# A change to a kernel

A Trainium2 kernel in raw Bass. Each change is traced through the code before it is run; then its result is given, and at the end why.

## The inputs

From the reference program:

~~~python
D_MODEL = 2048
BATCH = 1
SEQ = 256
DEPTH = 1
N_ATT_HEADS = 8
HEAD_DIM = 128
ATT_WIDTH = N_ATT_HEADS * HEAD_DIM
DILATED_PATTERNS = ((128, 1), (512, 4), (2048, 16))
ATT_BLOCK = 128
N_SGU_GROUPS = 8
SGU_WIDTH = 1024
SGU_GROUP_DIM = SGU_WIDTH // N_SGU_GROUPS
SGU_CHUNK = 128
N_BRANCHES = 2
BRANCH_WIDTH = 1024
IN_COLS = 3 * ATT_WIDTH + 2 * SGU_WIDTH + N_BRANCHES * D_MODEL
N_REL_BUCKETS = 32
REL_MAX_DISTANCE = 2048
N_EXPERTS = 16
N_EXPERT_GROUPS = 4
EXPERTS_PER_GROUP = N_EXPERTS // N_EXPERT_GROUPS
TOP_K = 2
D_EXPERT = 1024
DEEPNORM_ALPHA = (2 * DEPTH) ** 0.25
DEEPNORM_BETA = (8 * DEPTH) ** -0.25
LN_EPS = 1e-5
N_MOD = 6
kernel_name = "hybrid_dilated_sgu_grouped_moe_deepnorm"
_drawn_inputs = setup_inputs
def setup_inputs(seed: int = 0) -> dict:
    key = jax.random.key(seed)
    ks = jax.random.split(key, 24)
    nrm = lambda k, shape, s: jax.random.normal(k, shape, jnp.float32) * s
    D, L = D_MODEL, DEPTH
    return {
        'x': nrm(ks[0], (BATCH, SEQ, D), 1.0),
        'c': nrm(ks[1], (BATCH, D), 1.0),
        'rel_bias': nrm(ks[2], (N_REL_BUCKETS, N_ATT_HEADS), 0.5),
        'router_w': nrm(ks[3], (D, N_EXPERTS), D ** -0.5),
        'router_b': nrm(ks[4], (N_EXPERTS,), 0.01),
        'ada_w': nrm(ks[5], (L, D, N_MOD * D), D ** -0.5),
        'ada_b': nrm(ks[6], (L, N_MOD * D), 0.02),
        'w_in': nrm(ks[7], (L, D, IN_COLS), D ** -0.5),
        'sgu_ln_g': 1.0 + nrm(ks[8], (L, SGU_WIDTH), 0.02),
        'sgu_ln_b': nrm(ks[9], (L, SGU_WIDTH), 0.02),
        'sgu_w': nrm(ks[10], (L, N_SGU_GROUPS, SGU_CHUNK, SGU_CHUNK), SGU_CHUNK ** -0.5),
        'sgu_b': 1.0 + nrm(ks[11], (L, N_SGU_GROUPS, SGU_CHUNK), 0.02),
        'w_branch': nrm(ks[12], (L, N_BRANCHES, BRANCH_WIDTH, D), BRANCH_WIDTH ** -0.5),
        'w_out': nrm(ks[13], (L, D, D), DEEPNORM_BETA * D ** -0.5),
        'ln1_g': 1.0 + nrm(ks[14], (L, D), 0.02),
        'ln1_b': nrm(ks[15], (L, D), 0.02),
        'ln2_g': 1.0 + nrm(ks[16], (L, D), 0.02),
        'ln2_b': nrm(ks[17], (L, D), 0.02),
        'exp_w_gate': nrm(ks[18], (L, N_EXPERTS, D, D_EXPERT), D ** -0.5),
        'exp_w_up': nrm(ks[19], (L, N_EXPERTS, D, D_EXPERT), D ** -0.5),
        'exp_w_down': nrm(ks[20], (L, N_EXPERTS, D_EXPERT, D), DEEPNORM_BETA * D_EXPERT ** -0.5),
    }
def setup_inputs(seed=0):
    import zlib
    import numpy as np
    out = dict(_drawn_inputs(seed))
    spreads = {}
    factors = {'router_b': 8.0,
     'sgu_ln_g': 3.626,
     'sgu_ln_b': 8.0,
     'sgu_b': 3.578,
     'ln2_g': 2.903,
     'ln2_b': 2.827}
    for name, (base, spread) in spreads.items():
        noise = np.random.default_rng([zlib.crc32(name.encode()), seed]).standard_normal(out[name].shape)
        drawn = base * np.exp(spread * noise) if base else spread * noise
        out[name] = __import__('jax').numpy.asarray(drawn.astype(out[name].dtype))
    for name, factor in factors.items():
        out[name] = (out[name] * factor).astype(out[name].dtype)
    return out
~~~

## The kernel

This version passes the check below. Parts that the changes do not touch are left out, as marked.

~~~python
from contextlib import ExitStack
import concourse.bass as bass
from concourse import mybir
F32 = mybir.dt.float32
I32 = mybir.dt.int32
ALU = mybir.AluOpType
ACT = mybir.ActivationFunctionType
AX_X = mybir.AxisListType.X
P = 128
D = 2048
T = 256
TT = T // P
# ... lines 13 to 16 left out
NE = 16
# ... lines 18 to 26 left out
SLOT = KC * UW
# ... lines 28 to 72 left out
for _i, (_kind, _j) in list(enumerate(W_UNITS))[BY_ROWS:]:
    for _m in range(4 if _kind == "branch" else 2):
        for _h in range(2):
            SCHEDULE.append(("part", _i, _m, _h))
# ... lines 77 to 91 left out
    return P // (CAP if x == 0 else EXTRA[x][1])
def rounds(x):
    return 4 // strips(x)
def pe_count(x, event):
    a = 2 * rounds(x) + 1
    return {"oneT": a, "h0": a + 1, "t0": a + 2, "h1": a + 3, "t1": a + 4, "y0": a + 5, "s0": a + 6, "y1": a + 7,
            "all": a + 8}[event]
def act_count(x, event):
    a = rounds(x) + 1
    return {"oneT": a, "h0": a + 1, "t0": a + 2, "h1": a + 3, "all": a + 4}[event]
def dve_count(x, event):
    a = 2 * rounds(x) + 1
    return {"tokens": a, "h0": a + 1, "h1": a + 2, "y0": a + 3, "s0": a + 4, "y1": a + 5, "all": a + 6}[event]
SUM_BANKS = (6, 7, 2, 3)
# ... lines 106 to 115 stand in the diff
BANK_JOBS = 2 + 2 * GRP
ADD_JOB = (0, 1, 3, 4, 5, 6, 8, 9)
GATHER_JOB = (7, 2)
def add_job(g, of, q, last):
    return g * BANK_JOBS + 1 + ADD_JOB[2 * of + q] - (last and of == GRP - 1)
def gather_job(g, pair):
    return g * BANK_JOBS + 1 + GATHER_JOB[pair] - (0 if pair else BANK_JOBS) if pair or g else 0
def program(nc, x_tok_d, x_T_d, c_T_d, rel_bias_d, router_w_d, router_b_d, ada_w_d, ada_b_d, ada_bT_d, w_in_d,
            sgu_g_d, sgu_b_d, sgu_wT_d, sgu_bias_d, w_branch_d, w_out_d, ln1_g_d, ln1_b_d, ln2_g_d, ln2_b_d,
            w_up_gate_d, w_down_d, square_d, slots_d, buckets_d, out_d):
    with ExitStack() as ctx:
        def sb(name, cols, dt=F32, parts=P):
            return ctx.enter_context(nc.sbuf_tensor(name, [parts, cols], dt))
        def sem(name):
            return ctx.enter_context(nc.semaphore(name))
        ring = sb("ring", RING * SLOT)
        region_a = sb("region_a", KC * T)
# ... lines 133 to 143 left out
        work = sb("work", 1024)
# ... lines 145 to 156 left out
        router_w = region_g[:, 3840:3840 + KC * NE]
        counts = sb("counts", NE, I32)
        psum = [ctx.enter_context(nc.psum_tensor(f"bank{i}", [P, 512], F32)) for i in range(8)]
        def slot(n):
            return ring[:, (n % RING) * SLOT:(n % RING + 1) * SLOT]
        ident = square[:, 0:P]
        upper = square[:, P:2 * P]
        xmT = region_a[:, :].rearrange("p (k t) -> p k t", t=T)
        acc = region_a[:, :].rearrange("p (a d) -> p a d", a=TT)
# ... lines 166 to 177 left out
        sgu_b = region_x[:, 3072:4096]
        x1 = region_x[:, :].rearrange("p (a d) -> p a d", a=TT)
        gating_bias = work[:, :]
        biased = [work2[:, 0:512], work2[:, 512:1024]]
        ln1g, ln1b = region_e[:, :], region_d[:, :]
        ln2g, ln2b = region_g[:, 0:D], region_g[:, D:2 * D]
        xx = [None] + [t[:, a:a + KC * n].rearrange("p (k s) -> p k s", s=n)
                       for t, a, n in ((region_c, 0, 32), (region_c, 512, 32), (region_c, 1024, 64), (region_d, 0, 64))]
        hot = region_e[:, 0:TT * GRP * CAP].rearrange("p (a e s) -> p a e s", a=TT, e=GRP)
        hotw = region_e[:, 512:768].rearrange("p (a n) -> p a n", a=TT)
        hotx = region_e[:, 768:896].rearrange("p (a s) -> p a s", a=TT)
        hotwx = region_e[:, 896:1152].rearrange("p (a n) -> p a n", a=TT)
        passing = region_e[:, 1152:1664]
        back = [t[:, a:a + T].rearrange("p (a t) -> p a t", a=TT)
                for t, a in [(region_d, 1024 + T * r) for r in range(4)] + [(region_e, 1664)]]
# ... lines 193 to 198 stand in the diff
        tmp = [work[:, 0:512], work[:, 512:1024]]
        prob = [work2[:, 0:384], work2[:, 384:768]]
        ada_rows = sb("ada_rows", 2 * UW)
        back0 = [back[0], ada_rows[:, 0:T].rearrange("p (a t) -> p a t", a=TT)]
        pT = region_g[:, 2048:2048 + 2 * 3 * P]
        pTs = [pT[:, 0:3 * P], pT[:, 3 * P:]]
        ada_row = [ada_rows[:, 0:UW], ada_rows[:, UW:]]
        att_o = small[:, 0:16]
        nmax2 = [att_o[:, 0:2], att_o[:, 2:4]]
        rsum2 = [att_o[:, 4:6], att_o[:, 6:8]]
        rinv = att_o[:, 8:10]
        zstat = small[:, 16:16 + 2 * G * 6].rearrange("p (n s) -> p n s", s=6)
        zmv = small[:, 112:112 + 2 * G * 2].rearrange("p (n s) -> p n s", s=2)
        zrstd = small[:, 144:160]
        lstat = small[:, 160:160 + TT * 24].rearrange("p (a n s) -> p a n s", a=TT, s=6)
        lmv = small[:, 208:212].rearrange("p (a s) -> p a s", s=2)
        lrstd = small[:, 212:214]
        router_b = small[:, 216:232]
        lgT = work[0:NE, 0:T]
# ... lines 218 to 248 left out
        first_out = sem("first_chunk_taken_dve")
# ... lines 250 to 256 left out
        s_ln2 = sem("ln2_loaded")
        s_toed = sem("toeplitz_stored")
        s_toe = sem("toeplitz_loaded")
        s_out = sem("out_stored")
# ... lines 261 to 297 left out
        l_var = sem("ln_var_ready")
        l_std = sem("ln_std_ready")
# ... lines 300 to 308 left out
        mask_ready = sem("mask_ready")
        place_full = sem("place_full")
        routed = sem("routed")
        hot_ready = sem("hot_ready")
        hotw_ready = sem("hotw_ready")
        t_full = sem("turned_full")
        t_taken = sem("turned_taken")
        m_full = [sem(f"bank{b}_full") for b in SUM_BANKS]
        m_taken = [sem(f"bank{b}_taken") for b in SUM_BANKS]
        h_full = sem("h_full")
        h_silu = sem("h_silu")
        hid_ready = sem("hid_ready")
        y_full = sem("y_full")
        y_ready = sem("y_ready")
# ... lines 323 to 329 stand in the diff
            v_part = region_b[:, :] if odd else slot(n)[:, 0:8 * UW]
            z_part = region_d[:, :] if odd else slot(n)[:, 8 * UW:12 * UW]
            return v_part.rearrange("p (u kn) -> p u kn", u=2), z_part.rearrange("p (u kn) -> p u kn", u=1)
        def half_loaded(eng, n, h):
            if n in ODD_ROWS:
                eng.wait_ge(odd_rows[h], 16 * (ODD_ROWS.index(n) + 1))
            else:
                eng.wait_ge(loaded[n % RING][h], 16 * fills(n))
        def e_half_loaded(eng, g, t, h):
            i, use = place_of(t, h), (2 * t + h) // E_PLACES
            before = 0 if i == E_PLACES - 1 else fills(NFRONT + i // 2) - 1
            eng.wait_ge(expert_landed(t, h), g * (16 * uses(i)) + 16 * (before + use + 1))
        def expert_half(t, h):
            i = place_of(t, h)
# ... lines 344 to 362 left out
        def _(sp):
            def first_condition(c):
                cols = slice(c * KC * P, (c + 1) * KC * P)
                for m in (SC1, SH1):
                    sp.dma_start(slot(AT["ada", ADA_UNITS.index((m, 0))])[:, cols], ada_w_d[m * 4][:, cols])\
                      .then_inc(first_ada[c], 16)
            def first_row(c):
                for dst, kind, width in zip(row_parts(AT["rows", 0]), ("v", "z"), (2, 1)):
                    first, cols = IN_COL[kind] // UW, slice(c * UW, (c + 1) * UW)
                    sp.dma_start(dst[:, :, cols], w_in_d[first:first + width, :, cols].rearrange("u p n -> p u n"))\
                      .then_inc(first_rows[c], 16)
            def x_part(r):
                cols = slice(r * 4 * T, (r + 1) * 4 * T)
                sp.dma_start(region_a[:, cols], x_T_d[:, cols]).then_inc(s_xT[r], 16)
            def store_bias_rows():
                sp.wait_ge(s_toer, 1)
                rows = toe_row.rearrange("h (o j) -> h o j", o=1).to_broadcast([H, P, TOE])
                sp.dma_start(toe_dram[:, :, :], rows).then_inc(s_toed, 16)
            def load_bias():
                sp.wait_ge(s_toed, 16)
                blocks = bass.AP(toe_dram[:, :, :].tensor, P - 1, [[TOE - 1, P], [P * TOE, H], [1, T]])
                sp.dma_start(toep, blocks).then_inc(s_toe, 16)
            def load_gating():
                sp.dma_start(sgu_wT[:, :], sgu_wT_d).then_inc(s_sguw, 16)
                sp.dma_start(sgu_g, sgu_g_d.to_broadcast([P, G * P])).then_inc(s_sgubc, 16)
                sp.dma_start(sgu_b, sgu_b_d.to_broadcast([P, G * P])).then_inc(s_sgubc, 16)
                sp.dma_start(gating_bias, sgu_bias_d.to_broadcast([P, G * P])).then_inc(s_sgubc, 16)
            def load_router():
                sp.dma_start(slots[:, :], slots_d).then_inc(s_router, 16)
                sp.dma_start(router_w[:, :], router_w_d).then_inc(s_router, 16)
                sp.dma_start(router_b, router_b_d.to_broadcast([P, NE])).then_inc(s_router, 16)
            def load_unit_half(n, h):
# ... lines 395 to 405 left out
                sp.dma_start(slot(n)[:, half], src[:, half]).then_inc(loaded[n % RING][h], 16)
            after_unit = {BY_ROWS + 1: store_bias_rows, BY_ROWS + 2: load_gating, BY_ROWS + 3: load_bias,
                          BY_ROWS + 4: load_router}
            sp.dma_start(cT[:, :], c_T_d).then_inc(s_c, 16)
# ... lines 410 to 417 left out
            sp.wait_ge(first_mm, 2)
# ... lines 419 to 421 left out
            sp.wait_ge(ada_mm, 2)
            load_unit_half(RING, 1)
            load_unit_half(RING + 1, 1)
            for n, (kind, i) in list(enumerate(STREAM))[RING + 2:]:
                if kind != "rows":
                    unit_used(sp, n - RING)
                if kind == "rows":
                    for part, (dst, kind, width) in enumerate(zip(row_parts(n), ("v", "z"), (2, 1))):
                        if i >= 2:
                            sp.wait_ge(rows_used, 2 * (i - 2) + part + 1)
                        landed = odd_rows[part] if n in ODD_ROWS else loaded[n % RING][part]
                        first = IN_COL[kind] // UW
                        rows = w_in_d[first:first + width, :, i * 4 * UW:(i + 1) * 4 * UW]
                        sp.dma_start(dst, rows.rearrange("u p kn -> p u kn")).then_inc(landed, 16)
# ... lines 436 to 442 left out
            def load_half(g, t, h):
                e, s = expert_at(g, t // E_UNITS), t % E_UNITS
                part = slice(h * SLOT // 2, (h + 1) * SLOT // 2)
                src = w_up_gate_d[bass.ds(e, 1), s, :, part] if s < 4 else w_down_d[bass.ds(e, 1), s - 4, :, part]
                sp.dma_start(expert_half(t, h), src.rearrange("o p n -> p (o n)")).then_inc(expert_landed(t, h), 16)
            def half_multiplied(g, t, h):
                ne, s = g * GRP + t // E_UNITS, t % E_UNITS
                if (s, h) in ((1, 1), (3, 1)):
                    sp.wait_ge(h_full, ne * 2 + (s + 1) // 2)
                elif h == 1 and s >= 4:
                    sp.wait_ge(y_full, ne * 2 + s - 3)
                else:
                    sp.wait_ge(half_used, ne * HALVES + HALF_NO[s, h] + 1)
                sp.sem_inc(slot_freed, 1)
            for t in range(RING):
                unit_used(sp, NFRONT + t - RING)
                for h in range(2):
                    load_half(0, t, h)
            sp.wait_ge(lg_full, TT)
            load_half(0, RING, 0)
            with sp.Fori(0, NE // GRP - 1) as g:
                for i in range(E_PLACES, TURN_HALVES):
                    half_multiplied(g, (i - E_PLACES) // 2, (i - E_PLACES) % 2)
                    load_half(g, i // 2, i % 2)
                for i in (E_PLACES - 1, *range(E_PLACES - 1)):
                    half_multiplied(g, LAST_USE[i] // 2, LAST_USE[i] % 2)
                    load_half(g, GRP * E_UNITS + i // 2, i % 2)
            for i in range(E_PLACES, TURN_HALVES):
                half_multiplied(NE // GRP - 1, (i - E_PLACES) // 2, (i - E_PLACES) % 2)
                load_half(NE // GRP - 1, i // 2, i % 2)
            half_multiplied(NE // GRP - 1, LAST_USE[E_PLACES - 1] // 2, LAST_USE[E_PLACES - 1] % 2)
            sp.dma_start(ln2g, ln2_g_d.to_broadcast([P, D])).then_inc(s_ln2, 16)
            sp.dma_start(ln2b, ln2_b_d.to_broadcast([P, D])).then_inc(s_ln2, 16)
# ... lines 476 to 482 stand in the diff
        def _(pool):
            pool.memset(eps[:, :], EPS).then_inc(s_ones, 1)
            pool.memset(ones[:, :], 1.0).then_inc(s_ones, 1)
            pool.memset(cond_pad[:, :], 0.0).then_inc(s_pad, 1)
            pool.memset(ada_bias[:, :], 0.0).then_inc(s_biaspad, 1)
            pool.wait_ge(s_sguw, 16)
            w3 = sgu_wT[:, :].rearrange("p (g t) -> p g t", g=G)
            pool.affine_select(out=w3, in_=w3, compare_op=ALU.is_ge, fill=0.0, base=0,
                               pattern=[[0, G], [1, P]], channel_multiplier=-1).then_inc(causal, 1)
        def sum_bank(x, a, c):
            spare = psum[4] if x == 4 else psum[EXTRA[x][2]]
            four = (psum[6], psum[7], psum[4] if strips(x) == 4 else psum[5], spare)
            if strips(x) == 4:
                if a is None:
# ... lines 497 to 551 left out
        def pair_due(g, le):
            if le == 1:
                return g, 1
            if le == GRP - 1 and g < NE // GRP - 1:
                return g + 1, 0
            return None
        def expert_pe(pe, mm, g, le, xs):
            ne = g * GRP + le
            last_turn = g == NE // GRP - 1
# ... lines 561 to 584 left out
            def turn(src, blocks=2):
                for b in range(blocks):
                    last = nc.tensor.transpose(psum[5][:, b * P:(b + 1) * P], src[:, b * P:(b + 1) * P], ident)
# ... lines 588 to 592 left out
            def add_up(of, q):
                pe.wait_ge(y_ready, (g * GRP + of) * 2 + 3 + q)
# ... lines 595 to 601 left out
            def turn_weights():
                pe.wait_ge(hotw_ready, ne + 1)
                pe.wait_ge(t_taken, ne * 3 + 1)
                turn(hotw.rearrange("p a n -> p (a n)")).then_inc(t_full, 1)
                pe.wait_ge(t_taken, ne * 3 + 2)
            def extra(sec):
                def run(x):
# ... lines 609 to 629 left out
                    elif sec == "turn":
                        for q in range(R):
# ... lines 632 to 635 left out
                            for i in range(4):
                                last = nc.tensor.transpose(own[:, i * P:(i + 1) * P], passing[:, i * P:(i + 1) * P],
                                                           ident)
# ... lines 639 to 656 left out
                    elif sec == "turn E":
                        pe.wait_ge(xd, d("h1"))
                        pe.wait_ge(t_taken, ne * 3 + 3)
# ... lines 660 to 702 left out
            if len(xs) == 1:
                extra("gather")(1)
                pe.wait_ge(y_ready, ne * 2 + 1)
# ... lines 706 to 709 left out
            elif len(xs) == 2:
                extra("gather")(1)
                pe.wait_ge(y_ready, ne * 2 + 1)
# ... lines 713 to 720 left out
            elif xs:
                pe.wait_ge(y_ready, ne * 2 + 1)
# ... lines 723 to 727 left out
            else:
                pe.wait_ge(y_ready, ne * 2 + 1)
# ... lines 730 to 743 left out
            pe.wait_ge(y_ready, ne * 2 + 2)
# ... lines 745 to 764 left out
            pe.wait_ge(t_taken, ne * 3 + 3)
# ... lines 766 to 785 left out
            pe.wait_ge(t_taken, ne * 3 + 4)
# ... lines 787 to 815 left out
        def _(pe):
            def mm(out, lhsT, rhs, start, stop):
                return nc.tensor.matmul(out, lhsT, rhs, start=start, stop=stop)
            def ada_step(a):
# ... lines 820 to 830 left out
                if m in (G1, G2):
                    last = mm(psum[7][:, :], ones[:, :], src, True, True)
                else:
                    for c in range(4):
                        last = mm(psum[7][:, c:c + 1], src[:, c * P:(c + 1) * P], ones[:, 0:1], True, True)
# ... lines 836 to 864 left out
            def first_step(c):
# ... lines 866 to 869 left out
                if c > 0:
                    pe.wait_ge(first_out, c)
                for half in range(2):
                    last = mm(psum[7][:, half:half + 1], ada_row[c % 2][:, half * P:(half + 1) * P], ones[:, 0:1],
# ... lines 874 to 878 left out
            def first_rows_part(c, jobs):
                wv, wz = row_parts(AT["rows", 0])
                for i, m in jobs:
                    w = wz[:, 0, c * UW:(c + 1) * UW] if i == 2 else wv[:, i, c * UW:(c + 1) * UW]
                    last = mm(psum[job_bank(JOB[i, m])][:, :], xmT[:, c, m * P:(m + 1) * P], w, c == 0, False)
# ... lines 884 to 888 left out
            mm(psum[5][0:H, 0:TOE], rel[:, :], buckets, True, True).then_inc(s_toep, 1)
# ... lines 890 to 909 left out
            for r in range(1, 4):
                half_loaded(pe, AT["rows", r], 0)
                wv, wz = row_parts(AT["rows", r])
                for i in range(BY_ROWS):
                    w = (wz[:, 0, :] if i == 2 else wv[:, i, :]).rearrange("p (k n) -> p k n", k=4)
                    for m in range(TT):
# ... lines 916 to 921 left out
                        for kk in range(4):
                            if i == 0 and m == 0:
                                pe.wait_ge(xm_ready, 4 * r + kk + 1)
                            last = mm(psum[job_bank(JOB[i, m])][:, :], xmT[:, 4 * r + kk, m * P:(m + 1) * P],
# ... lines 926 to 932 left out
            def part(i, m, h):
# ... lines 934 to 950 left out
                if kind == "branch":
                    src = attT if h == 0 else uT
                    for k in range(8):
                        last = mm(bank[:, h * T:(h + 1) * T], w[:, 8 * h + k, m * P:(m + 1) * P], src[:, k, :],
                                  k == 0, k == 7)
                elif by_rows:
                    src = mixT if kind == "out" else xmT
                    for k in range(8 * h, 8 * h + 8):
                        last = mm(bank[:, :], src[:, k, m * P:(m + 1) * P], w[:, k, :], k == 0, k == KC - 1)
                else:
                    c = 2 * m + h
                    for k in range(KC):
                        if c == 0 and k == 8:
                            half_loaded(pe, n, 1)
                        last = mm(bank[:, h * T:(h + 1) * T], w[:, k, c * P:(c + 1) * P], xmT[:, k, :],
# ... lines 966 to 968 left out
            def att(s):
                if s < H:
# ... lines 971 to 974 left out
                    mm(psum[4][:, 0:P], qT[:, s, 0:P], kT[:, s, 0:P], True, True)
                    mm(psum[4][:, P:3 * P], qT[:, s, P:T], kT[:, s, :], True, True).then_inc(sc_full, 1)
                if 1 <= s <= H:
# ... lines 978 to 981 left out
                    for b in range(3):
                        last = nc.tensor.transpose(psum[5][:, b * P:(b + 1) * P], pr[:, b * P:(b + 1) * P], ident)
                    last.then_inc(pt_full, 1)
                if s >= 2:
# ... lines 986 to 990 left out
                    mm(psum[6][:, 0:T], v[:, 0, h * P:(h + 1) * P], ptb[:, 0:T], True, False)
                    mm(psum[6][:, P:T], v[:, 1, h * P:(h + 1) * P], ptb[:, T:3 * P], False, True).then_inc(o_full, 1)
            def mix(m):
# ... lines 994 to 1003 left out
                for q in range(4):
                    grp = 4 * (m % 2) + q
                    out = bank[:, q * P:(q + 1) * P]
                    last = mm(out, zv[:, a, grp * P:(grp + 1) * P], sgu_wT[:, grp * P:(grp + 1) * P], True, True)
                last.then_inc(mix_full, 1)
            def turn_x1(a, m):
# ... lines 1010 to 1012 left out
                for kk in range(4):
                    k = 4 * m + kk
                    last = nc.tensor.transpose(psum[4 + m][:, kk * P:(kk + 1) * P], x1[:, a, k * P:(k + 1) * P], ident)
                last.then_inc(xt_full, 1)
            def logits(a, m):
# ... lines 1018 to 1021 left out
                for k in range(4 * m, 4 * m + 4):
                    last = mm(psum[a][0:NE, 0:P], router_w[:, k * NE:(k + 1) * NE], hmT[:, k, a * P:(a + 1) * P],
# ... lines 1024 to 1026 left out
            for step in SCHEDULE:
                if step == ("part", NW - 1, 1, 1):
                    for m in range(3):
                        turn_x1(0, m)
                if step[0] == "part":
                    part(*step[1:])
# ... lines 1033 to 1049 left out
            for a in range(TT):
                last = nc.tensor.transpose(psum[4][:, a * NE:(a + 1) * NE], lgT[:, a * P:(a + 1) * P], ident[0:NE, 0:NE])
            last.then_inc(lg_turned, 1)
            pe.wait_ge(mask_ready, 1)
            mm(psum[5][:, 0:NE], upper, mask[:, 0:NE], True, True)
            mm(psum[5][:, NE:2 * NE], ones[:, :], mask[:, 0:NE], True, False)
            mm(psum[5][:, NE:2 * NE], upper, mask[:, NE:2 * NE], False, True)
            mm(psum[5][:, 2 * NE:3 * NE], ones[:, :], mask[:, 0:NE], True, False)
            mm(psum[5][:, 2 * NE:3 * NE], ones[:, :], mask[:, NE:2 * NE], False, True).then_inc(place_full, 1)
            pe.wait_ge(routed, 1)
            kinds = [mybir.EngineType.PE]
            pe.addr_align(bass.FETCH_BLOCK_INSTRUCTIONS, offset=LOOP_SLOT, max_nops=0)
            nc.br("pe_experts", engines=kinds)
            with nc.body("pe_experts", valid_engines=kinds):
                asked = []
                large_announced[0] = pe.mark_branch_hint_location()
                gather_pair(pe, 0, 0)
                for g in range(NE // GRP):
                    for le in range(GRP):
                        e = expert_at(g, le)
                        count = pe.value_load(counts[0:1, e:e + 1], min_val=0, max_val=T)
                        here = few_tokens(pe, f"pe{g}_{le}", count, lambda xs: expert_pe(pe, mm, g, le, xs),
                                          large_announced.get(g) if le == 0 else None)
# ... lines 1073 to 1078 stand in the diff
        def take_pair(act, g, pair):
            for b in range(len(SUM_BANKS)):
                act.wait_ge(m_full[b], gather_job(g, pair) + 1)
                for kk in range(4):
                    k = 4 * b + kk
                    ins = act.activation(xe[:, k, pair * P:(pair + 1) * P], psum[SUM_BANKS[b]][:, kk * P:(kk + 1) * P],
                                         ACT.Identity, scale=modcol[:, 2 * KC + k:2 * KC + k + 1],
                                         bias=modcol[:, 3 * KC + k:3 * KC + k + 1])
                ins.then_inc(m_taken[b], 1)
        def expert_act(act, g, le, xs):
            ne = g * GRP + le
            def take_turned(x, j):
                C = strips(x)
                out = hidT[x][:, 4 * j:4 * j + 4, :].rearrange("p (c a) s -> p a c s", c=C)
                return act.activation(out, psum[5][:, 0:4 // C * P].rearrange("p (a c s) -> p a c s", a=4 // C, c=C),
                                      ACT.Copy)
            def extra(sec):
                def run(x):
# ... lines 1097 to 1102 left out
                    if sec == "A":
                        for q in range(rounds(x)):
                            act.wait_ge(xp, ne * pe_count(x, "all") + 2 * q + 1)
                            act.activation(passing, own[:, :], ACT.Copy).then_inc(xa, 1)
                        act.wait_ge(xp, p("oneT"))
                        act.activation(back[x].rearrange("p a t -> p (a t)"), psum[5][:, 0:2 * P], ACT.Copy)\
# ... lines 1109 to 1123 left out
            def take_weights():
                act.wait_ge(t_full, ne * 3 + 1)
                act.activation(back0[le % 2].rearrange("p a t -> p (a t)"), psum[5][:, 0:2 * P], ACT.Copy)\
                   .then_inc(t_taken, 1)
# ... lines 1128 to 1132 left out
            for j, (one, two) in enumerate((("B", "C"), ("D", "E"))):
# ... lines 1134 to 1140 left out
                take_turned(0, j).then_inc(t_taken, 1)
# ... lines 1142 to 1147 left out
        def _(act):
# ... lines 1149 to 1162 left out
            for c in range(4):
# ... lines 1164 to 1169 left out
                ins = act.activation(ada_row[c % 2][:, 0:2 * P], psum[6][:, 0:2 * P], ACT.Copy)
# ... lines 1171 to 1174 left out
                if c == 0:
                    act.wait_ge(s_toep, 1)
                    act.activation(toe_row, psum[5][0:H, 0:TOE], ACT.Copy).then_inc(s_toer, 1)
            for a in range(2, ADA_FIRST):
# ... lines 1179 to 1182 left out
                act.activation(ada_row[a % 2], psum[6][:, :], ACT.Copy).then_inc(ada_acc, 1)
            def evict(i, m):
# ... lines 1185 to 1190 left out
                if kind == "q":
                    ins = act.activation(qT[:, chunk:chunk + 2, :], pair, ACT.Copy)
                elif kind == "k":
                    ins = act.activation(kT[:, chunk:chunk + 2, :], pair, ACT.Copy)
                elif kind == "v":
                    ins = act.activation(v[:, m, j * UW:(j + 1) * UW], src, ACT.Copy)
# ... lines 1197 to 1208 left out
            def ada_take(a):
                m, j = ADA_UNITS[a]
                act.wait_ge(ada_sum, a + 1)
                if m == G1:
                    ins = act.activation(g1b[:, j * UW:(j + 1) * UW], psum[7][:, :], ACT.Copy)
                elif m == G2:
                    c, q = j % 2, j // 2
                    half = slice(64 * c, 64 * c + 64)
                    act.activation(g2x[half, q * UW:(q + 1) * UW], psum[7][half, :], ACT.Copy)
                    for i in range(2):
                        strip = slice(64 * c + 32 * i, 64 * c + 32 * i + 32)
                        ins = act.activation(g2n[strip, q * 256:(q + 1) * 256], psum[7][strip, i * 256:(i + 1) * 256],
                                             ACT.Copy)
                else:
                    col = (2 if m == SC2 else 3) * KC + 4 * j
                    ins = act.activation(modcol[:, col:col + 4], psum[7][:, 0:4], ACT.Copy)
                ins.then_inc(ada_outa, 1)
            def att(s):
# ... lines 1227 to 1233 left out
                if s >= 2:
                    act.wait_ge(o_full, s - 1)
                    act.activation(attT[:, s - 2, :], psum[6][:, 0:T], ACT.Copy).then_inc(o_taken, 1)
# ... lines 1237 to 1239 left out
            for step in SCHEDULE:
                if step[0] == "part" and step[3] == 1 and not by_dve(JOB[step[1], step[2]]):
# ... lines 1242 to 1257 left out
            def root(first, a):
                act.wait_ge(l_var, first + a + 1)
                act.activation(lrstd[:, a:a + 1], lmv[:, a, 1:2], ACT.Sqrt, bias=eps[:, :]).then_inc(l_std, 1)
# ... lines 1261 to 1268 left out
            def copy_logits(a):
                act.wait_ge(lg_full, a + 1)
                act.activation(lgT[:, a * P:(a + 1) * P], psum[a][0:NE, 0:P], ACT.Copy).then_inc(lg_copied, 1)
# ... lines 1272 to 1277 left out
            for m in range(3):
                modulate(1, m)
            copy_logits(1)
            act.wait_ge(lg_sub, 1)
            act.activation(aff, aff, ACT.Exp).then_inc(lg_exp, 1)
            for a in range(TT):
                act.activation(acc[:, a, :], x1[:, a, :], ACT.Copy, scale=ALPHA).then_inc(acc_ready, 1)
            act.wait_ge(routed, 1)
            take_pair(act, 0, 0)
            asked = []
            for g in range(NE // GRP):
                for le in range(GRP):
                    e = expert_at(g, le)
                    count = act.value_load(counts[0:1, e:e + 1], min_val=0, max_val=T)
                    here = few_tokens(act, f"act{g}_{le}", count, lambda xs: expert_act(act, g, le, xs))
# ... lines 1293 to 1298 stand in the diff
        @block.vector
        def _(dve):
            links = [0]
            def link(ins):
                links[0] += 1
                ins.then_inc(link_dve, 1)
                dve.wait_ge(link_dve, links[0])
            link(dve.memset(rel[BUCKETS:BUCKETS + 1, :], 1.0))
            dve.sem_inc(s_relone, 1)
            dve.wait_ge(s_cond, 1)
            def scaled(x, gamma, beta, a, first, done):
                def columns(t, q):
                    return t[..., q * 512:(q + 1) * 512]
                def centred(q):
                    part = columns(x[:, a, :], q)
                    return dve.scalar_tensor_tensor(out=part, in0=part, scalar=lmv[:, a, 0:1], in1=columns(gamma, q),
                                                    op0=ALU.subtract, op1=ALU.mult)
                dve.wait_ge(l_var, first + a + 1)
                centred(0)
                dve.wait_ge(l_std, first + a + 1)
                link(dve.reciprocal(lrstd[:, a:a + 1], lrstd[:, a:a + 1]))
                for q in range(4):
                    part = columns(x[:, a, :], q)
                    dve.scalar_tensor_tensor(out=part, in0=part, scalar=lrstd[:, a:a + 1], in1=columns(beta, q),
                                             op0=ALU.mult, op1=ALU.add).then_inc(done, 1)
                    if q < 3:
                        link(centred(q + 1))
            def ada_take(a):
# ... lines 1327 to 1333 left out
                if m == SH1:
                    dve.wait_ge(ada_out, a + 1)
                    dve.wait_ge(s_xT[j], 16)
                    for k in range(4 * j, 4 * j + 4):
                        dve.tensor_scalar(xmT[:, k, :], xmT[:, k, :], modcol[:, k:k + 1],
                                          modcol[:, KC + k:KC + k + 1], ALU.mult, ALU.add).then_inc(xm_ready, 1)
            def ada_part(a, ks):
# ... lines 1341 to 1347 left out
                if gain and ks[0] == 0:
                    dve.wait_ge(s_bias, 16)
                    link(dve.tensor_scalar(dst, ada_bias[:, :], ident[:, 4 * m + j:4 * m + j + 1], None, ALU.mult))
                w = slot(AT["ada", a]).rearrange("p (k n) -> p k n", n=UW)
                for k in ks:
                    if k == 8:
                        half_loaded(dve, AT["ada", a], 1)
                    if k == 0 and not gain:
                        ins = dve.tensor_scalar(dst, w[:, 0, :], condT[:, 0:1], None, ALU.mult)
                    else:
                        ins = dve.scalar_tensor_tensor(out=dst, in0=w[:, k, :], scalar=condT[:, k:k + 1], in1=dst,
                                                       op0=ALU.mult, op1=ALU.add)
                    if k < KC - 1:
                        link(ins)
# ... lines 1362 to 1366 left out
            for c in range(4):
# ... lines 1368 to 1375 left out
                if c < 3:
                    ins.then_inc(first_out, 1)
                    dve.wait_ge(first_out, c + 1)
# ... lines 1379 to 1382 left out
                dve.tensor_scalar(xmT[:, c, :], xmT[:, c, :], modcol[:, c:c + 1], modcol[:, KC + c:KC + c + 1],
                                  ALU.mult, ALU.add).then_inc(xm_ready, 1)
# ... lines 1385 to 1391 left out
            def att(s):
                if s < H:
# ... lines 1394 to 1399 left out
                    dve.scalar_tensor_tensor(out=pr[:, 0:P], in0=psum[4][:, 0:P], scalar=QSCALE,
                                             in1=toep[:, s, P:T], op0=ALU.mult, op1=ALU.add)
                    ins = dve.scalar_tensor_tensor(out=pr[:, P:3 * P], in0=psum[4][:, P:3 * P], scalar=QSCALE,
                                                   in1=toep[:, s, :], op0=ALU.mult, op1=ALU.add)
# ... lines 1404 to 1413 left out
                if s < H:
                    dve.wait_ge(s_exp, s + 1)
                    link(dve.reciprocal(rinv, rsum2[s % 2]))
                    dve.tensor_scalar(pr[:, 0:P], pr[:, 0:P], rinv[:, 0:1], None, ALU.mult)
                    ins = dve.tensor_scalar(pr[:, P:3 * P], pr[:, P:3 * P], rinv[:, 1:2], None, ALU.mult)
                    ins.then_inc(p_norm, 1)
            def gating_norm():
# ... lines 1421 to 1425 left out
                link(ins)
# ... lines 1427 to 1430 left out
                link(dve.reciprocal(zrstd, zrstd))
                for a in range(TT):
                    for q in range(G):
                        n = a * G + q
                        z = zv[:, a, q * P:(q + 1) * P]
                        ins = dve.tensor_scalar(z, z, zmv[:, n, 0:1], zrstd[:, n:n + 1], ALU.subtract, ALU.mult)
                link(ins)
                for a in range(TT):
                    ins = dve.tensor_tensor(zv[:, a, :], zv[:, a, :], sgu_g, ALU.mult)
                link(ins)
# ... lines 1441 to 1443 left out
            def gated(m):
# ... lines 1445 to 1448 left out
                link(dve.tensor_tensor(mixed, psum[4 + m % 3][:, :], gating_bias[:, half * 512:(half + 1) * 512],
                                       ALU.add))
                dve.tensor_tensor(u, u, mixed.rearrange("p (q t) -> p q t", q=4), ALU.mult).then_inc(mix_taken, 1)
            def evict(i, m):
# ... lines 1453 to 1457 left out
                if kind == "branch":
                    dve.wait_ge(act_emptied, evictions(JOB[i - 1, m // 2]))
                    ins = dve.tensor_tensor(t, bank, gates[:, m, :, :].rearrange("p b t -> p (b t)"), ALU.mult)
# ... lines 1461 to 1463 left out
                else:
# ... lines 1465 to 1467 left out
                    dve.tensor_tensor(t, bank, g1b[:, cols], ALU.mult).then_inc(dve_emptied, 1)
                    dve.wait_ge(dve_emptied, evictions(job))
                    link(dve.scalar_tensor_tensor(out=x1[:, m, cols], in0=x1[:, m, cols], scalar=ALPHA, in1=t,
                                                  op0=ALU.mult, op1=ALU.add))
                    ins = dve.bn_stats(lstat[:, m, j, :], x1[:, m, cols])
                    if j == 3:
                        link(ins)
                        if m == 0:
                            dve.wait_ge(s_ln1, 32)
                        dve.bn_aggr(lmv[:, m, :], lstat[:, m, :, :].rearrange("p n s -> p (n s)")).then_inc(l_var, 1)
                        scaled(x1, ln1g, ln1b, m, 0, x1_ready)
            for step in SCHEDULE:
                if step[0] == "part" and step[3] == 1 and by_dve(JOB[step[1], step[2]]):
# ... lines 1481 to 1489 left out
                elif step == ("ada", len(ADA_UNITS) - 1):
# ... lines 1491 to 1496 left out
                    link(dve.memset(gcmp, 0.0))
# ... lines 1498 to 1500 left out
            for kk in range(4):
                k = KC - 4 + kk
                ins = dve.tensor_scalar(hmT[:, k, P:T], psum[7][:, kk * P:(kk + 1) * P],
                                        modcol[:, 2 * KC + k:2 * KC + k + 1],
                                        modcol[:, 3 * KC + k:3 * KC + k + 1], ALU.mult, ALU.add)
# ... lines 1506 to 1508 left out
            lg = psum[4][:, 0:2 * NE]
            link(dve.tensor_tensor(tiles(aff, NE), tiles(lg, NE),
                                   router_b.rearrange("p (a e) -> p a e", a=1).to_broadcast([P, TT, NE]), ALU.add))
            link(dve.tensor_reduce(gsc[:, 0:TT], tiles(aff, NE), AX_X, ALU.max))
            for a in range(TT):
                ins = dve.tensor_scalar(aff[:, a * NE:(a + 1) * NE], aff[:, a * NE:(a + 1) * NE], gsc[:, a:a + 1],
                                        None, ALU.subtract)
            ins.then_inc(lg_sub, 1)
            dve.wait_ge(lg_exp, 1)
            link(dve.tensor_reduce(gsc[:, 0:TT], tiles(aff, NE), AX_X, ALU.add))
            link(dve.reciprocal(gsc[:, 2:2 + TT], gsc[:, 0:TT]))
            for a in range(TT):
                ins = dve.tensor_scalar(aff[:, a * NE:(a + 1) * NE], aff[:, a * NE:(a + 1) * NE],
                                        gsc[:, 2 + a:3 + a], None, ALU.mult)
            link(ins)
            def ranks(out, val, buf, n):
# ... lines 1525 to 1533 left out
                link(ins)
                link(dve.tensor_reduce(out.rearrange("p (n j) -> p n j", j=4), c.rearrange("p n i j -> p n j i"),
                                       AX_X, ALU.add))
            ranks(rank, aff, cmp_, TT * NG)
            link(dve.tensor_scalar(sel, rank, 1.5, None, ALU.is_lt))
            link(dve.tensor_tensor(best, sel, aff, ALU.mult))
            link(dve.tensor_reduce(gsc, best.rearrange("p (n j) -> p n j", j=4), AX_X, ALU.add))
            ranks(grank, gsc, gcmp, TT)
            link(dve.tensor_scalar(grank, grank, 0.5, None, ALU.is_lt))
            in_best = grank.rearrange("p (n o) -> p n o", o=1).to_broadcast([P, TT * NG, 4])
            dve.tensor_tensor(mask.rearrange("p (n j) -> p n j", j=4), sel.rearrange("p (n j) -> p n j", j=4),
                              in_best, ALU.mult).then_inc(mask_ready, 1)
            link(dve.tensor_tensor(best.rearrange("p (n j) -> p n j", j=4), best.rearrange("p (n j) -> p n j", j=4),
                                   in_best, ALU.mult))
            link(dve.tensor_reduce(gsc[:, 0:TT], tiles(best, NE), AX_X, ALU.add))
            link(dve.reciprocal(gsc[:, 2:2 + TT], gsc[:, 0:TT]))
            for a in range(TT):
                ins = dve.tensor_scalar(wts[:, a * NE:(a + 1) * NE], best[:, a * NE:(a + 1) * NE],
                                        gsc[:, 2 + a:3 + a], None, ALU.mult)
            link(ins)
            dve.wait_ge(place_full, 1)
            link(dve.scalar_tensor_tensor(out=place, in0=psum[5][:, 0:2 * NE], scalar=-FAR, in1=mask,
                                          op0=ALU.add, op1=ALU.mult))
            link(dve.tensor_scalar(place, place, FAR, None, ALU.add))
            dve.tensor_copy(counts[:, :], psum[5][:, 2 * NE:3 * NE]).then_inc(routed, 1)
            dve.wait_ge(routed, 1)
            dve.wait_ge(acc_ready, TT)
            dve.sem_inc(y_ready, 2)
            for b in range(len(SUM_BANKS)):
                dve.sem_inc(m_taken[b], 1)
            dve.sem_inc(t_taken, 1)
# ... lines 1565 to 1576 left out
            def turn_of_experts(g, more):
                def expert_dve(ne, e, le, xs):
                    def extra(sec):
                        def run(x):
# ... lines 1581 to 1588 left out
                            if sec == "A":
                                for a in range(TT):
                                    dve.tensor_scalar(hotx[:, a, 0:n], slots[:, first:first + n], chosen(e, a), None,
                                                      ALU.is_equal)
                                    ins = dve.tensor_scalar(hotwx[:, a, :].rearrange("p (c s) -> p c s", s=n),
                                                            slot_no(first, n, C), chosen(e, a), weight(e, a),
                                                            ALU.is_equal, ALU.mult)
                                ins.then_inc(xd, 1)
                                for q in range(R):
# ... lines 1598 to 1604 left out
                                    dve.tensor_tensor(dst, own[:, :].rearrange("p (i c s) -> p i c s", i=4, c=C),
                                                      col(2), ALU.mult).then_inc(xd, 1)
# ... lines 1607 to 1611 left out
                            elif sec in "BD":
# ... lines 1613 to 1615 left out
                                dve.tensor_tensor(hidx[x], hidx[x], own[:, m:2 * m], ALU.mult).then_inc(xd, 1)
                                dve.wait_ge(xd, d(event))
                            else:
# ... lines 1619 to 1622 left out
                                dve.tensor_tensor(passing[:, 0:m], own[:, 0:m], gate, ALU.mult).then_inc(xd, 1)
                                dve.wait_ge(xp, p("all" if q else "s0"))
                                dst = acc[:, :, q * 1024:(q + 1) * 1024].rearrange("p a (c n) -> p a c n", c=C)
# ... lines 1626 to 1640 left out
                    def add(bank, q, a, c):
                        dst = acc[:, a, q * 1024 + c * 512:q * 1024 + (c + 1) * 512]
                        return dve.tensor_tensor(dst, bank[:, :], dst, ALU.add)
                    def scale(q):
                        dve.wait_ge(y_full, ne * 2 + 1 + q)
                        dve.tensor_tensor(ysb[q], psum[q][:, :], g2x[:, q * UW:(q + 1) * UW], ALU.mult)\
                           .then_inc(y_ready, 1)
# ... lines 1648 to 1659 left out
                    for j, (one, two) in enumerate((("B", "C"), ("D", "E"))):
# ... lines 1661 to 1664 left out
                        dve.tensor_tensor(hid[j], silu_g[j], psum[j][:, 256:512], ALU.mult).then_inc(hid_ready, 1)
# ... lines 1666 to 1684 left out
                for le in range(GRP):
# ... lines 1686 to 1689 left out
                    for a in range(TT):
                        ins = dve.tensor_scalar(hotw[:, a, :].rearrange("p (c s) -> p c s", s=CAP),
                                                slot_no(0, CAP, 2), chosen(e, a), weight(e, a),
                                                ALU.is_equal, ALU.mult)
                    ins.then_inc(hotw_ready, 1)
                    here = few_tokens(dve, f"dve{le}{where}", count, lambda xs: expert_dve(ne, e, le, xs))
                    asked.append((ne, e, count, here))
                def rest():
                    for le, (ne, e, count, here) in enumerate(asked):
                        more_tokens(dve, f"dve{le}{where}", mybir.EngineType.DVE, count, here,
                                    lambda xs: expert_dve(ne, e, le, xs))
                return rest
            mark_tokens(0, 0)
            with nc.Fori(0, NE // GRP - 1, engines=[mybir.EngineType.DVE], hint_back_edge=True) as g:
                rest = turn_of_experts(g, True)
            rest_last = turn_of_experts(NE // GRP - 1, False)
            dve.wait_ge(s_ln2, 32)
            for a in range(TT):
                for q in range(4):
# ... lines 1709 to 1716 stand in the diff
def kernel(**inputs):
    import numpy as np
    import concourse.bacc as bacc
    from concourse.bass_utils import run_bass_kernel_spmd
    a = {k: np.asarray(v) for k, v in inputs.items()}
    square = np.zeros((P, 2 * P), np.float32)
    square[:, :P] = np.eye(P)
    square[:, P:] = np.triu(np.ones((P, P)), 1)
    slots = np.broadcast_to(np.arange(T, dtype=np.float32), (P, T))
    buckets = np.zeros((BUCKETS + 1, TOE), np.float32)
    for j in range(TOE):
        dist = T - 1 - j
        times = sum(dist >= 0 and dist % d == 0 and dist <= w for w, d in PATTERNS)
        buckets[BUCKETS, j] = np.log(times) if times else -1e30
        if times:
# ... lines 1732 to 1742 left out
    gate_up = gate_up.reshape(NE, 2, 2, 8, P, 2, UW).transpose(0, 5, 2, 4, 3, 1, 6).reshape(NE, 4, P, SLOT)
    down = a["exp_w_down"][0].reshape(NE, 8, P, 2, 1024).transpose(0, 3, 2, 1, 4).reshape(NE, 2, P, SLOT)
    arrays = {
# ... lines 1746 to 1749 left out
        "router_w": a["router_w"].reshape(KC, P, NE).transpose(1, 0, 2).reshape(P, KC * NE),
# ... lines 1751 to 1773 left out
~~~

## The check

Each version is built for the chip and then run in the instruction-level simulator with its race detector on. The run must end, and the outputs must be finite and agree with the reference within bounds. A version can fail by a data race, a semaphore race, a deadlock, NaN or inf, wrong values, a read of memory that it has not written, or a refusal by the build. The simulator fills memory that was never written with NaN and refuses most reads of bytes that still belong to an earlier tile. The race detector takes semaphore waits and drains, with what follows from them, as order. Queue order serves between TensorE's matmuls and transposes, except in the row-tile case below; on another engine it does not order a compute instruction's write after an earlier compute instruction's read, whatever the distance. It also counts as data races, when nothing orders them, two engines on one PSUM bank and 32-partition quadrant, reads included; two matmuls from different row tiles of one tiling mode into one bank and quadrant; and two Pool instructions in which different Q7 cores both read or both write the same 16 partitions, the cores being counted from each operand's start partition. A wait on an engine's compute instruction covers its earlier compute instructions. Most reads of SBUF or PSUM bytes last written under another tensor's name are refused, padding included.

## Change 1, to the kernel above

~~~diff
--- before.py
+++ after.py
@@ -106,10 +106,11 @@
 HALF_NO = {sh: n for n, sh in enumerate(((0, 0), (0, 1), (1, 0), (2, 0), (2, 1), (3, 0), (4, 0), (5, 0)))}
 HALVES = len(HALF_NO)
 E_PLACES = 7
-LOOP_SLOT = 104
+LOOP_SLOT = 84
 TURN_HALVES = 2 * GRP * E_UNITS
 def place_of(t, h):
     return (2 * t + h) % TURN_HALVES % E_PLACES
+NORM_BANKS = (0, 1, 4, 5)
 LAST_USE = [max(range(i, TURN_HALVES, E_PLACES)) for i in range(E_PLACES)]
 def uses(i):
     return len(range(i, TURN_HALVES, E_PLACES))
@@ -193,6 +194,7 @@
         hidT = [region_f[:, a:a + 8 * n].rearrange("p (k s) -> p k s", s=n)
                 for a, n in ((0, 64), (512, 32), (768, 32), (1024, 64), (1536, 64))]
         ysb = [sgu_wT[:, 0:512], sgu_wT[:, 512:1024]]
+        row_scale = work[:, 0:P]
         silu_g = [work[:, 0:256], work[:, 256:512]]
         hid = [work2[:, 0:256], work2[:, 256:512]]
         hidx = [None, work[:, 512:640], work[:, 640:768], work[:, 768:1024], work2[:, 512:768]]
@@ -323,7 +325,11 @@
         x_pe = [None] + [sem(f"extra{x}_pe") for x in EXTRA]
         x_act = [None] + [sem(f"extra{x}_act") for x in EXTRA]
         x_dve = [None] + [sem(f"extra{x}_dve") for x in EXTRA]
-        out_ready = sem("out_ready")
+        out_ready = sem("second_tile_ready")
+        tile_out = sem("first_tile_ready")
+        centred_ready = sem("centred_part_ready")
+        scale_ready = sem("diagonal_scale_ready")
+        normed_full = sem("normed_part_full")
         block = ctx.enter_context(nc.Block())
         def row_parts(n):
             odd = n in ODD_ROWS
@@ -476,7 +482,7 @@
             for a in range(TT):
                 for q in range(4):
                     cols = slice(q * 512, (q + 1) * 512)
-                    sp.wait_ge(out_ready, 4 * a + q + 1)
+                    sp.wait_ge(out_ready if a else tile_out, q + 1)
                     sp.dma_start(out_d[a * P:(a + 1) * P, cols], acc[:, a, cols]).then_inc(s_out, 16)
             sp.wait_ge(s_out, 16 * 4 * TT)
         @block.gpsimd
@@ -1073,6 +1079,16 @@
                         asked.append((g, le, count, here))
                 nc.br("pe_experts_end", engines=kinds)
             nc.switch_bb("pe_experts_end")
+            pe.wait_ge(s_ln2, 32)
+            pe.wait_ge(y_ready, 2 * NE + 2)
+            pe.wait_ge(t_taken, 3 * NE + 1)
+            for q in range(4):
+                mm(psum[NORM_BANKS[q]][:, :], ident, ln2b[:, q * 512:(q + 1) * 512], True, False)
+            pe.wait_ge(scale_ready, 1)
+            for q in range(4):
+                pe.wait_ge(centred_ready, q + 1)
+                mm(psum[NORM_BANKS[q]][:, :], row_scale, acc[:, 0, q * 512:(q + 1) * 512], False, True)\
+                  .then_inc(normed_full, 1)
             for g, le, count, here in asked:
                 more_tokens(pe, f"pe{g}_{le}", mybir.EngineType.PE, count, here,
                             lambda xs: expert_pe(pe, mm, g, le, xs))
@@ -1293,6 +1309,10 @@
                     asked.append((g, le, count, here))
             for a in range(TT):
                 root(TT, a)
+            for q in range(4):
+                act.wait_ge(normed_full, q + 1)
+                act.activation(acc[:, 0, q * 512:(q + 1) * 512], psum[NORM_BANKS[q]][:, :], ACT.Copy)\
+                   .then_inc(tile_out, 1)
             for g, le, count, here in asked:
                 more_tokens(act, f"act{g}_{le}", mybir.EngineType.Activation, count, here,
                             lambda xs: expert_act(act, g, le, xs))
@@ -1709,8 +1729,17 @@
                     ins = dve.bn_stats(lstat[:, a, q, :], acc[:, a, q * 512:(q + 1) * 512])
                 link(ins)
                 dve.bn_aggr(lmv[:, a, :], lstat[:, a, :, :].rearrange("p n s -> p (n s)")).then_inc(l_var, 1)
-            for a in range(TT):
-                scaled(acc, ln2g, ln2b, a, TT, out_ready)
+                if a == 0:
+                    dve.wait_ge(l_var, TT + 1)
+                    for q in range(4):
+                        part = acc[:, 0, q * 512:(q + 1) * 512]
+                        dve.scalar_tensor_tensor(out=part, in0=part, scalar=lmv[:, 0, 0:1],
+                                                 in1=ln2g[:, q * 512:(q + 1) * 512], op0=ALU.subtract, op1=ALU.mult)\
+                           .then_inc(centred_ready, 1)
+                    dve.wait_ge(l_std, TT + 1)
+                    link(dve.reciprocal(lrstd[:, 0:1], lrstd[:, 0:1]))
+                    dve.tensor_scalar(row_scale, ident, lrstd[:, 0:1], None, ALU.mult).then_inc(scale_ready, 1)
+            scaled(acc, ln2g, ln2b, 1, TT, out_ready)
             rest()
             rest_last()
 _OUT = (1, T, D)
~~~

### Trace

1. Hunks in order.
 - `LOOP_SLOT` goes from 104 to 84. Its printed use is `pe.addr_align(..., offset=LOOP_SLOT, max_nops=0)`. `NORM_BANKS = (0, 1, 4, 5)` is new.
 - `row_scale = work[:, 0:P]` is an alias over `silu_g[0]` and `tmp[0]`.
 - Semaphores: `out_ready` is renamed; `tile_out`, `centred_ready`, `scale_ready` and `normed_full` are new.
 - SP waits on `tile_out` for a=0 and `out_ready` for a=1, at values 1..4.
 - PE gains four beta matmuls and four scale matmuls after `pe_experts_end`.
 - ACT gains four PSUM copies into `acc[:, 0]` after both `root` calls.
 - DVE centres tile 0 and writes the diagonal; `scaled` now runs only for a=1.

2. Arithmetic. Centred part q is (acc - mean) * gamma. `row_scale` is `ident` times the per-partition 1/std, so row p holds rstd[p] on the diagonal. The matmul gives lhsT.T @ rhs, so output row p is rstd[p] * centred[p]. The first matmul, `ident` with `ln2b`, gives beta, because `ln2b` is broadcast over 128 partitions. The sum is rstd*(x-mean)*gamma + beta, as `scaled` computes it. All operands are fp32 and the off-diagonal products are zero times finite values. Values hold.

3. Operand legality. `ident` and `row_scale` are [128,128] in SBUF, and each rhs is [128,512] in SBUF. The output is [128,512] fp32, exactly one 2 KiB bank. ACT reads PSUM and writes SBUF with Copy, which is allowed. The DVE operands are all in SBUF from partition 0. K=128 takes all rows, so no second row tile is involved.

4. Accumulation flags. The first matmul of each bank has start=True, stop=False, and the second has False, True. Each of the four groups has its own bank, so no start clears another group's bits. Between them PE executes only waits. The `more_tokens` calls follow the whole section in the source. Nothing printed shows them writing these banks between the two matmuls.

5. Do the PE counts come out? `dve.sem_inc(y_ready, 2)` plus two per expert from `scale` gives 2*16+2 = 34, and the wait is `2 * NE + 2` = 34. The existing `add_up` for expert 15, q=1 waits for 15*2+3+1 = 34, the same number. `t_taken` starts at 1 and gains one in `take_weights` and two through `take_turned`, so it reaches 1+48 = 49. `3 * NE + 1` is 49, and expert 15's own wait `ne*3+4` is 49 too. `s_ln2` receives two DMAs of 16, and 32 is the full total. All are reachable.

6. Are banks 0 and 1 free at the beta matmuls? Their last ordinary readers are `scale(0)` and `scale(1)`, which read `psum[q]`. The final `y_ready` comes from `scale(1)`, and it covers the earlier DVE reads. The silu and `hid` reads of `psum[j]` precede the y matmuls. This closes for the ordinary path.

7. Are banks 4 and 5 free? ACT's ordinary reads of bank 5 end with the second `take_turned`, covered by `t_taken` 49. Bank 4 appears in the expert code through `sum_bank`, where extras use `(psum[6], psum[7], psum[4] or psum[5], spare)`. DVE adds those sums after `xp` reaches `"all"`. If the last expert had more tokens than `CAP`, is that DVE read before the beta matmul? For earlier experts the next `hotw_ready` follows DVE's adds of the previous expert's extras, and the last expert has no successor. The wait for `y_ready` 34 covers the extras only if the final `scale(1)` follows their last add, or if PE's extra path waits for `xd`. Both sequences lie in omitted lines (among 609 to 785 and 1666 to 1684), and the last expert's token count, loaded at run time, is not shown. This stays an open risk, not a finding.

8. DVE order for tile 0. The `bn_stats` calls are linked, then `bn_aggr` makes `l_var` TT+1 = 3. `dve.wait_ge(l_var, TT + 1)` orders `lmv` before its use, and the `bn_stats` reads before the in-place writes. The q parts are disjoint. `l_std` 3 comes from `root(TT, 0)`, which waits for that same `l_var`. The linked reciprocal is complete before `tensor_scalar` reads `lrstd`. The last wait needs only ACT, so there is no cycle.

9. `row_scale` bytes. `work[:, 0:128]` was last used as `silu_g[0]`, written by ACT and read by DVE in the `hid` product. ACT's write precedes that product. DVE's read precedes the link waits on `bn_stats` and on the reciprocal, which cover earlier DVE instructions, so the overwrite is ordered. `hidx` starts at column 512. The printed PE reader of these columns is the transpose of `lgT`, finished long before through `lg_turned`. PE reads the diagonal after `scale_ready` 1. Closed by that wait.

10. `acc[:, 0]` passes through three engines. DVE writes part q and increments `centred_ready`; PE waits q+1, reads it, and increments `normed_full` from the matmul. ACT waits q+1 and writes the same bytes. For q=0 the values are 1, 1, 1; for q=2 they are 3, 3, 3; for q=3 they are 4, 4, 4. ACT's write follows PE's read and, through it, DVE's write and statistics. SP stores after `tile_out` q+1. While ACT reads bank 0, PE may write bank 1, 4 or 5. These are different banks, so no collision.

11. Tile 1. In the second trip, statistics write `lstat[:, 1]` and `lmv[:, 1]`, and `l_var` reaches 4. `scaled(..., 1, TT, out_ready)` waits for 4 on `l_var` and on `l_std`, touching only `lrstd[:, 1:2]` and `acc[:, 1]`. `root(TT, 1)` waits for 4 before ACT enters its copy loop. DVE reaches that without needing `tile_out`, so ACT is not held for ever. `out_ready` goes 1..4 and SP waits for 1..4.

12. `ln2b` aliasing. It lies in `region_g[:, D:2*D]`, over `pT` and `router_w`. Both loads were issued after the last `half_multiplied` in the passing code. PE's new read is behind `s_ln2` 32. It only reads, as DVE does, so the sharing is harmless.

13. `LOOP_SLOT`. The printed PE code before the loop does not change, while code after it grows. Whether 84 suits the emitted layout depends on how the builder places `nc.body`, and the Trainium skill does not say. It affects instruction placement, not data. Four more semaphores are added, and the total in use cannot be formed here.

14. Weighing. Counts, values and the three-engine handoff close. The riskiest new access is the beta matmul into banks 4 and 5. `pe.wait_ge(t_taken, 3 * NE + 1)` closes it for the ordinary path; an extra batch in the last expert could leave a PSUM race that the printed lines do not settle. A build refusal over the alignment offset is less likely. The forecast is a pass, with a race as the main alternative.

Verdict before the run: it passes the check (chance of passing: 79 in 100).

### Result

The version passed the check. It also gave the right result on a Trainium2 chip.

## Why change 1 passed

A near version failed with a data race:

~~~text
RaceCondition: Single-core race (core 0)
READ(region_a) without proper synchronization with prior op WRITE(region_a) which is DVE instruction #896, but this READ is only synchronized with DVE instructions through #895. The current op is SDMA packets on HWDGE queue of SP (qSPDynamicHW) engines 0,1,2,3,4,5,6,7,8,9,10,11,12,13,14,15 (#319 on engine 0).
Prior Instruction I-43056 : DVE TensorTensor wait:S[bank6_full]>=37 out=[dt.float32@region_a_set:[[4096, 128], [1, 512]]] in=[dt.float32@bank6_set:[[512, 128], [1, 512]], dt.float32@region_a_set:[[4096, 128], [1, 512]]] op=AluOpType.add  update:S[bank6_taken]++1
[cut]
~~~

From that version to this one:

~~~diff
--- before.py
+++ after.py
@@ -327,5 +327,5 @@
         x_dve = [None] + [sem(f"extra{x}_dve") for x in EXTRA]
         out_ready = sem("second_tile_ready")
-        first_out = sem("first_tile_ready")
+        tile_out = sem("first_tile_ready")
         centred_ready = sem("centred_part_ready")
         scale_ready = sem("diagonal_scale_ready")
@@ -483,5 +483,5 @@
                 for q in range(4):
                     cols = slice(q * 512, (q + 1) * 512)
-                    sp.wait_ge(out_ready if a else first_out, q + 1)
+                    sp.wait_ge(out_ready if a else tile_out, q + 1)
                     sp.dma_start(out_d[a * P:(a + 1) * P, cols], acc[:, a, cols]).then_inc(s_out, 16)
             sp.wait_ge(s_out, 16 * 4 * TT)
@@ -1313,5 +1313,5 @@
                 act.wait_ge(normed_full, q + 1)
                 act.activation(acc[:, 0, q * 512:(q + 1) * 512], psum[NORM_BANKS[q]][:, :], ACT.Copy)\
-                   .then_inc(first_out, 1)
+                   .then_inc(tile_out, 1)
             for g, le, count, here in asked:
                 more_tokens(act, f"act{g}_{le}", mybir.EngineType.Activation, count, here,
~~~

The easiest break is SP's gate on the tile 0 stores. `sp.wait_ge(out_ready if a else tile_out, q + 1)` holds only if nothing but ACT's copy loop raises that semaphore. Here `tile_out = sem("first_tile_ready")` has its own name. Its only printed increments are the four on the PSUM copies, so values 1 to 4 each mean a finished part.

The near version wrote `first_out = sem("first_tile_ready")`. The kernel already has `first_out = sem("first_chunk_taken_dve")`, and the later binding replaces it before the engine code is traced. DVE's `ins.then_inc(first_out, 1)` under `if c < 3` therefore raised it to 3 near the kernel's start, and SP's waits for 1, 2 and 3 were already met. The message shows the effect: an SP-queue DMA reads `region_a`, which holds `acc`, while ordered only through DVE #895; the add #896 still writes there. That these are the tile 0 stores is likely, since the message does not name the DMA's line.

The rule comes from the message and the stated check: the read needs a wait that covers the write. With `tile_out`, the order runs from DVE by `centred_ready`, through PE by `normed_full`, then ACT and SP. The chip run also gave the right result.

The trace in hindsight. The forecast was right. Step 10 decided it by tracing `centred_ready`, `normed_full` and `tile_out`. It did not ask whether a new name rebinds an old one, the fault the near version had.

Step 4 is false in "Between them PE executes only waits": between the two matmuls of each bank stand three others, all in other banks. Step 11 is false in "touching only `lrstd[:, 1:2]` and `acc[:, 1]`": `scaled` also reads `lmv[:, 1, 0:1]`, `ln2g` and `ln2b`. Step 7 is inexact in "after `xp` reaches `"all"`": the printed wait is `p("all" if q else "s0")`, so the sums of the first half wait only for `"s0"`.

Step 7 rested on left-out lines; the result shows no race for these inputs, and a last expert with more tokens is not run unless they held one. The step 13 doubts are settled: the build took `LOOP_SLOT = 84` and the four added semaphores.

To carry over. When a change adds a semaphore to a long program whose engine functions share one scope, search for its Python name: a rebinding lets earlier increments meet the new wait. Then count every increment made under that name.
